# A change to a kernel

A Trainium2 kernel in raw Bass. Each change is traced through the code before it is run; then its result is given, and at the end why.

## The inputs

From the reference program:

~~~python
D_MODEL = 1024
BATCH = 1
SEQ = 512
DEPTH = 1
HG_HEADS = 4
HG_HEAD_K = 128
HG_HEAD_V = 128
HG_KEY = HG_HEADS * HG_HEAD_K
HG_VAL = HG_HEADS * HG_HEAD_V
GLA_HEADS = 4
GLA_HEAD_K = 64
GLA_HEAD_V = 128
GLA_KEY = GLA_HEADS * GLA_HEAD_K
GLA_VAL = GLA_HEADS * GLA_HEAD_V
GLA_GATE_RANK = 16
GLA_GATE_NORMALIZER = 16.0
MIX_WIDTH = HG_VAL + GLA_VAL
IN_SPLITS = (HG_KEY, HG_KEY, HG_VAL, HG_VAL, GLA_KEY, GLA_KEY, GLA_VAL, GLA_GATE_RANK, GLA_VAL)
IN_WIDTH = sum(IN_SPLITS)
CHUNK = 64
PEER_HEADS = 8
PEER_N_KEYS = 128
PEER_N_EXPERTS = PEER_N_KEYS * PEER_N_KEYS
PEER_QUERY_DIM = 256
PEER_HALF = PEER_QUERY_DIM // 2
PEER_TOPK = 16
PEER_BLOCK = 128
EPS = 1e-6
D_MIX = D_MODEL
HEAD_DIM = 64
RET_WIDTH = D_MIX // 2
SB_WIDTH = D_MIX - RET_WIDTH
N_RET_HEADS = RET_WIDTH // HEAD_DIM
N_SB_HEADS = SB_WIDTH // HEAD_DIM
RET_CHUNK = 128
SB_BLOCK = 128
ROPE_BASE = 10000.0
IN_COLS = 4 * RET_WIDTH + 3 * SB_WIDTH
N_KEYS = 128
N_EXPERTS = N_KEYS * N_KEYS
def setup_inputs(seed=0):
    out = dict(first_inputs(seed))
    for name, value in second_inputs(seed + 1).items():
        if name != "x":
            out[name + "_2"] = value
    return out
def setup_inputs(seed=0):
    import zlib
    import numpy as np
    out = dict(_drawn_inputs(seed))
    spreads = {}
    factors = {'hg_lower_logits': 3.486,
     'hg_norm_g': 2.736,
     'sb_q_gain_2': 2.977,
     'sb_k_gain_2': 3.081,
     'gla_norm_g': 3.164,
     'norm2_g': 2.691}
    for name, (base, spread) in spreads.items():
        noise = np.random.default_rng([zlib.crc32(name.encode()), seed]).standard_normal(out[name].shape)
        drawn = base * np.exp(spread * noise) if base else spread * noise
        out[name] = __import__('jax').numpy.asarray(drawn.astype(out[name].dtype))
    for name, factor in factors.items():
        out[name] = (out[name] * factor).astype(out[name].dtype)
    return out
~~~

## The kernel

This version passes the check below. Parts that the changes do not touch are left out, as marked.

~~~python
from contextlib import ExitStack
import numpy as np
import concourse.bass as bass
from concourse import mybir
F32 = mybir.dt.float32
U32 = mybir.dt.uint32
I32 = mybir.dt.int32
ALU = mybir.AluOpType
ACT = mybir.ActivationFunctionType
AX_X = mybir.AxisListType.X
P = 128
D = 1024
KC = D // P
SEQ = 512
NT = SEQ // P
SEC = 512
CHUNK = 64
NCH = SEQ // CHUNK
EPS = 1e-6
NH, TOPK, NKEY = 8, 16, 128
SLOTS = NH * TOPK
RING = 4
GATHERED = (0, 1)
DENSE = (2, 3)
ND = len(DENSE) * P
QUARTERS = 4
QA = NKEY // QUARTERS
BODIES = NH
BLOCKS = QA // BODIES
UV = 4
BATCH = 4
BATCHES = ND // BATCH // BODIES
STEP_GROUPS = len(GATHERED) * (NH * TOPK // RING) // (QUARTERS * BODIES)
AHEAD = 4
GROUPS = SLOTS // RING
IN_TILE = (64, 32, 16, 8, 4, 2, 1)
NLEV = len(IN_TILE) + 1
NEG = -3.0e38
TWO_PI = 6.283185307179586
ROUND = 12582912.0
# ... lines 41 to 59 left out
def by_scalar(batch):
    return batch % 4 != 3
class Chain:
    def __init__(self, eng, sem):
        self.eng, self.sem, self.n = eng, sem, 0
    def restart(self):
        self.eng.sem_clear(self.sem)
        self.n = 0
    def __call__(self, ins, lag=0):
        self.n += 1
        ins.then_inc(self.sem, 1)
        if self.n > lag:
            self.eng.wait_ge(self.sem, self.n - lag)
class Seen:
    def __init__(self, eng):
        self.eng, self.n = eng, {}
    def next(self, sem, by=1):
        self.n[sem.name] = self.n.get(sem.name, 0) + by
        self.eng.wait_ge(sem, self.n[sem.name])
def build(nc, a, out, mod_dram, two_pi):
    with ExitStack() as ctx:
        def sb(name, cols, dt=F32):
            return ctx.enter_context(nc.sbuf_tensor(name, [P, cols], dt))[:, :]
        def sem(name):
            return ctx.enter_context(nc.semaphore(name))
        psum = ctx.enter_context(nc.psum_tensor("psum", [P, 8 * 512], F32))[:, :]
        ps = [psum[:, n * 512:(n + 1) * 512] for n in range(8)]
        x = sb("x", NT * D).rearrange("p (t d) -> p t d", t=NT)
        hn = sb("hn", NT * D).rearrange("p (t d) -> p t d", t=NT)
# ... lines 89 to 93 left out
        modm = sb("mod", 6 * D)
        mod = modm.rearrange("p (r d) -> p r d", r=6)
        rows = sb("rows", 3 * D).rearrange("p (r d) -> p r d", r=3)
        tmp = sb("tmp", 12 * 256)
        srow = sb("srow", 1024)
# ... lines 99 to 101 left out
        def part(base, at_kib, kib, dt=F32):
            v = base[:, int(at_kib * 256):int((at_kib + kib) * 256)]
            return v if dt == F32 else v.bitcast(dt)
# ... lines 105 to 109 left out
        NQK = len(IN_TILE) + 2
# ... lines 111 to 134 left out
        gates = [part(big, 32 - 32 * b, 32) for b in range(2)]
        ub = [part(modm, 4 * b, 4).rearrange("p (k n) -> p k n", k=KC) for b in range(UV)]
        vb = [rows[:, 0, :], rows[:, 1, :], srow, part(tmp, 0, 4)]
        zero_row = modm[0:1, 4096:4608]
        iaT, nibT, gT = [hT[:, n, 0:ND] for n in range(3)]
        zg = [hT[:, 3 + n, 0:ND] for n in range(4)]
        ga = [hT[:, 7, b * 128:(b + 1) * 128].rearrange("p (t a) -> p t a", t=BATCH) for b in range(2)]
        hits = [part(lev_, 2 * b, 2) for b in range(2)]
        y = ysum = part(tmp, 8, 4)
        bv = [part(tmp, 0.5 * t, 0.5) for t in range(NT)]
        bp = [part(tmp, 2 + 0.5 * t, 0.5, U32) for t in range(NT)]
        pai = part(modm, 17, 0.5, U32)
        paf, ia, ib, idf = [part(modm, 17.5 + 0.5 * n, 0.5) for n in range(4)]
        idx = part(tmp, 4, 2, U32)
        gate = part(tmp, 6, 2)
        rqT, rkT, sqT, skT = [part(big, 8 * n, 8).rearrange("p (g n) -> p g n", g=4) for n in range(4)]
        rv = part(big, 32, 8).rearrange("p (t n) -> p t n", t=NT)
        sv = part(big, 40, 8).rearrange("p (t n) -> p t n", t=NT)
        rg = part(big, 48, 8).rearrange("p (t n) -> p t n", t=NT)
        dec = [part(big, 56 + 2 * b, 2) for b in range(2)]
        sin = part(big, 60, 0.5).rearrange("p (t n) -> p t n", t=NT)
        nsin = part(big, 60.5, 0.5).rearrange("p (t n) -> p t n", t=NT)
        cos = part(big, 61, 0.5).rearrange("p (t n) -> p t n", t=NT)
        ang = part(big, 61.5, 0.5).rearrange("p (t n) -> p t n", t=NT)
        turn = part(big, 62, 0.5).rearrange("p (t n) -> p t n", t=NT)
        rt = [part(tmp, 2 * n, 2) for n in range(2)]
        sq = part(tmp, 4, 2)
        t3 = part(tmp, 6, 2)
        ab = [part(tmp, 2 * n, 2) for n in range(2)]
        stay = [part(big, 8 * n, 8).rearrange("p (j n) -> p j n", j=NT) for n in range(2)]
        scr = part(tmp, 8, 4)
        pos = small[:, 200:204].bitcast(I32)
        posf = small[:, 204:208]
        freq = small[:, 208:240]
        iota = small[:, 240:256]
        ss = small[:, 0:32]
        var = small[:, 32:64]
        std = small[:, 64:96]
        rs = small[:, 96:128]
        nt_ = small[:, 128:160]
        a8, g8, c8 = [small[:, n:n + RING] for n in (160, 168, 176)]
        i8 = [small[:, 184 + 8 * b:184 + 8 * b + RING].bitcast(U32) for b in range(2)]
        ccol = sb("ccol", 64)
# ... lines 178 to 183 left out
        sticks = lev_[:, 0:3 * P].rearrange("p (m n) -> p m n", m=3)
        ada_b = [srow[0:1, 512:1024], tmp[0:1, 8 * 256:10 * 256]]
        mod_row = [rows[0:1, 2, 0:SEC], tmp[0:1, 10 * 256:12 * 256]]
        ones = sb("ones", P)
        c_top, c_dve, c_act, c_pool = sem("choice_step"), sem("dve_step"), sem("act_step"), sem("pool_step")
# ... lines 189 to 191 left out
        keys_in = sem("keys_landed")
        row_in = sem("rows_landed")
        w_landed = [sem(f"w_landed{s}") for s in range(2)]
        dec_in = [sem(f"decay_landed{s}") for s in range(2)]
# ... lines 196 to 199 left out
        tr_free = [sem(f"transposed_read{b}") for b in range(2)]
        src_ready = sem("to_transpose")
        ss_done = sem("squares_ready")
        var_ready = sem("variance_ready")
        std_ready = sem("deviation_ready")
        act_to_dve = sem("act_to_dve")
        dve_to_act = sem("dve_to_act")
        x_ready = sem("x_ready")
        ex_sub = sem("exponents_ready")
# ... lines 209 to 215 left out
        pv_done = sem("values_summed")
        pv_used = sem("values_read")
        low_done = sem("low_rank_done")
        low_copied = sem("low_rank_copied")
        low_used = sem("low_rank_read")
        sc_done = sem("keys_scored")
        sc_used = sem("key_scores_copied")
        top_ready = sem("experts_chosen")
        u_in = [sem(f"u_landed{b}") for b in range(RING)]
        v_in = [sem(f"v_landed{b}") for b in range(RING)]
        u_free, v_free = sem("u_slots_free"), sem("v_slots_free")
        act_in, act_out, c8_ready = sem("gelu_wanted"), sem("gelu_ready"), sem("weights_of_group_ready")
        ada_done = sem("modulation_done")
        ada_copied = sem("modulation_copied")
        ada_stored = sem("modulation_stored")
        mod_in = sem("modulation_landed")
        z_done = sem("sticks_scored")
        z_used = sem("sticks_read")
        ln_ready = sem("softplus_ready")
        sp_ready = sem("stays_ready")
        ar_done = sem("stick_logs_summed")
        w_exp = sem("weights_raised")
        wt_ready = sem("weights_ready")
        picks_ready = sem("dense_picks_ready")
        picks_turned = sem("dense_picks_turned")
        picks_copied = sem("dense_picks_copied")
        all_chosen = sem("all_experts_chosen")
        ub_in = [sem(f"u_block_landed{b}") for b in range(UV)]
# ... lines 244 to 251 left out
        def cols(w, k):
            return [(w, s * SEC) for s in range(k)]
# ... lines 254 to 260 left out
        before = [sum(outputs[:n]) for n in range(len(order) + 1)]
# ... lines 262 to 267 left out
        def _(sp):
            def load_section(n):
                w, at = order[n]
                if n >= 2:
                    if n - 2 in ada_at:
                        sp.wait_ge(ada_done, ada_at.index(n - 2) + 1)
                    else:
                        sp.wait_ge(pj_done, before[n - 1])
                sp.dma_start(wsec[n % 2], w[:, at:at + SEC].rearrange("(k p) n -> p k n", p=P)).then_inc(w_landed[n % 2], 16)
            def expert_blocks(layer):
                sp.wait_ge(all_chosen, layer + 1)
                with sp.Fori(0, NKEY // UV) as i:
                    for b in range(UV):
                        at = layer * NKEY + AHEAD + 1 - UV + b
                        sp.wait_ge(blk_done, i * UV + at)
                        sp.dma_start(ub[b], layer_uT[layer][:, bass.ds(i * (UV * D) + b * D, D)]
                                     .rearrange("p (k n) -> p k n", k=KC)).then_inc(ub_in[b], 16)
                        sp.wait_ge(blk_summed, i * UV + at)
                        sp.dma_start(vb[b], layer_v[layer][bass.ds(i * (UV * P) + b * P, P), :]).then_inc(vb_in[b], 16)
            for t in range(NT):
                sp.dma_start(x[:, t, :], a["x"][t * P:(t + 1) * P, :]).then_inc(x_in, 16)
            sp.dma_start(rows[:, 0, :], a["norm1_g"].partition_broadcast(P)).then_inc(row_in, 16)
            sp.dma_start(ident, a["c_ident"]).then_inc(cst_in, 16)
            sp.dma_start(levels, a["c_levels"]).then_inc(cst_in, 16)
# ... lines 292 to 297 left out
            with nc.allow_non_contiguous_dma(reason="a few hundred values, one to a partition"):
# ... lines 299 to 301 left out
                sp.dma_start(pos, a["positions_2"].rearrange("(t p) -> p t", p=P)).then_inc(cst_in, 16)
            sp.dma_start(srow[:, 0:128], a["hg_norm_g"].partition_broadcast(P)).then_inc(cst_in, 16)
            sp.dma_start(srow[:, 128:256], a["gla_norm_g"].partition_broadcast(P)).then_inc(cst_in, 16)
            sp.dma_start(rows[:, 1, :], a["norm2_g"].partition_broadcast(P)).then_inc(row_in, 16)
            def modulation(n):
                if n:
                    sp.wait_ge(ada_done, n)
                sp.dma_start(ada_b[n // NH], a["ada_b_2"][None, n * SEC:(n + 1) * SEC]).then_inc(ada_row_in, 16)
                if ada_at[n] + 2 < 25:
                    load_section(ada_at[n] + 2)
                sp.wait_ge(ada_copied, n + 1)
                sp.dma_start(mod_dram[:, n * SEC:(n + 1) * SEC], mod_row[n // NH]).then_inc(ada_stored, 16)
            for n in range(9):
                load_section(n)
            sp.wait_ge(low_done, 2)
            for n in range(NH):
                modulation(n)
            sp.wait_ge(pv_used, 8)
            sp.wait_ge(ada_stored, 16 * NH)
            sp.dma_start(keysT, layer_keys[0].rearrange("d (m n) -> d m n", m=16)).then_inc(keys_in, 16)
            sp.dma_start(rows[:, 2, :], a["norm_f_g"].partition_broadcast(P)).then_inc(keys_in, 16)
            for n in range(17, 23):
                load_section(n)
            sp.wait_ge(src_ready, 2 * NT)
            for n in range(NH, 12):
                modulation(n)
            sp.wait_ge(ada_stored, 16 * 12)
            expert_blocks(0)
            sp.wait_ge(dense_done, 1)
            sp.wait_ge(v_free, RING + len(GATHERED) * SLOTS)
            sp.dma_start(modm, mod_dram[0, :].partition_broadcast(P)).then_inc(mod_in, 16)
            load_section(25)
            load_section(26)
            sp.wait_ge(src_ready, 3 * NT)
            sp.dma_start(rows[:, 0, :], a["norm1_gain_2"].partition_broadcast(P)).then_inc(row_in, 16)
            sp.dma_start(rows[:, 1, :], a["norm2_gain_2"].partition_broadcast(P)).then_inc(row_in, 16)
            sp.dma_start(srow[:, 0:512], a["ret_norm_gain_2"].partition_broadcast(P)).then_inc(row_in, 16)
            sp.dma_start(srow[:, 512:576], a["sb_q_gain_2"].partition_broadcast(P)).then_inc(row_in, 16)
            sp.dma_start(srow[:, 576:640], a["sb_k_gain_2"].partition_broadcast(P)).then_inc(row_in, 16)
            sp.dma_start(srow[:, 640:704], a["sb_out_gain_2"].partition_broadcast(P)).then_inc(row_in, 16)
            sp.dma_start(lev_[:, 0:3 * P], a["c_sticks"]).then_inc(row_in, 16)
            for n in range(27, 32):
                load_section(n)
            for h in range(8):
                if h >= 2:
                    sp.wait_ge(wt_ready, NT * (h - 1))
                else:
# ... lines 349 to 351 left out
            load_section(33)
            sp.wait_ge(pv_used, 8 + 16)
            sp.dma_start(keysT, layer_keys[1].rearrange("d (m n) -> d m n", m=16)).then_inc(keys_in, 16)
            for n in range(34, 38):
# ... lines 356 to 365 left out
            def next_bank():
                n = n_out[0]
                n_out[0] += 1
                if n >= 2:
                    pe.wait_ge(pj_free[n % 2], n // 2)
                return ps[n % 2]
            def section():
                n = n_sec[0]
                n_sec[0] += 1
                pe.wait_ge(w_landed[n % 2], 16 * (n // 2 + 1))
                return wsec[n % 2]
            def project_tokens():
                w = section()
                for t in range(NT):
                    bank = next_bank()
                    for k in range(KC):
                        last = nc.tensor.matmul(bank, hT[:, k, t * P:(t + 1) * P], w[:, k, :], start=k == 0, stop=k == KC - 1)
                    last.then_inc(pj_done, 1)
            def project_columns():
                w = section()
                for c in range(SEC // P):
                    bank = next_bank()
                    for k in range(KC):
                        last = nc.tensor.matmul(bank, w[:, k, c * P:(c + 1) * P], hT[:, k, :], start=k == 0, stop=k == KC - 1)
                    last.then_inc(pj_done, 1)
            def transpose4(blocks):
                n = n_tr[0]
                n_tr[0] += 1
                if n >= 2:
                    pe.wait_ge(tr_free[n % 2], n // 2)
                for b, s in enumerate(blocks):
                    last = nc.tensor.transpose(ps[2 + n % 2][:, b * P:(b + 1) * P], s, ident)
                last.then_inc(tr_done, 1)
            def transposes_read():
                for b in range(2):
                    pe.wait_ge(tr_free[b], n_tr[0] // 2)
            def transpose_tokens():
                for t in range(NT):
                    seen.next(src_ready)
                    for b in range(2):
                        transpose4([hn[:, t, (4 * b + c) * P:(4 * b + c + 1) * P] for c in range(4)])
                transposes_read()
            def queries(layer):
                pe.wait_ge(keys_in, 16 * (2 + layer))
                def scores_of(m):
                    n = n_out[0] - 1 if m < 15 else n_out[0]
                    n -= 1
                    pe.wait_ge(pj_free[n % 2], n // 2 + 1)
                    if m >= 4:
                        pe.wait_ge(sc_used, 16 * layer + m - 3)
                    for t in range(NT):
                        last = nc.tensor.matmul(ps[4 + m % 4][:, t * P:(t + 1) * P], qst[m % 2][:, t * P:(t + 1) * P],
                                                keysT[:, m, :], start=True, stop=True)
                    last.then_inc(sc_done, 1)
# ... lines 420 to 438 left out
                def held(s, value):
                    pe.wait_ge(picks_copied, turned)
                    pe.wait_ge(s, value)
# ... lines 442 to 457 left out
                def block_in(e, i):
                    at = layer * NKEY + e
                    held(ub_in[e % UV], i * (BLOCKS // UV * 16) + (16 * (at // UV) + 16))
                    held(blk_gelu, i * BLOCKS + (at + AHEAD - 1))
                    for k in range(KC):
                        last = nc.tensor.matmul(ps[4 + e % 2][:, 0:ND], ub[e % UV][:, k, :], hT[:, k, ND:SEQ],
                                                start=k == 0, stop=k == KC - 1)
                    last.then_inc(blk_done, 1)
                def block_out(e, i):
                    at = layer * NKEY + e
                    held(vb_in[e % UV], i * (BLOCKS // UV * 16) + (16 * (at // UV) + 16))
                    held(blk_ready, i * BLOCKS + (at + 1))
                    for n in range(len(DENSE)):
                        for c in range(2):
                            last = nc.tensor.matmul(y_dense[n][:, c * 512:(c + 1) * 512], zg[e % 4][:, n * P:(n + 1) * P],
                                                    vb[e % UV][:, c * 512:(c + 1) * 512], start=False, stop=False)
                    last.then_inc(blk_summed, 1)
# ... lines 475 to 482 left out
                def step_(q, i, last_step=False):
                    for j in range(BLOCKS):
                        e = q * QA + j
                        if not (last_step and j >= BLOCKS - 2):
                            block_in(e + 2, i)
                        block_out(e, i)
                        if q + 1 < QUARTERS:
                            spread_batch(q + 1, i, 2 * j)
                            spread_batch(q + 1, i, 2 * j + 1)
# ... lines 492 to 540 left out
            def values(h, st, v_of, width, first=False):
                if not first:
                    seen.next(pv_used)
                for t in range(NT):
                    for j in range(t + 1):
                        last = nc.tensor.matmul(ps[0][:, t * width:(t + 1) * width], st[:, j, t * P:(t + 1) * P], v_of(j),
                                                start=j == 0, stop=j == t)
                last.then_inc(pv_done, 1)
            def values1(h):
                pe.wait_ge(st_ready, (h + 1) * NT)
                pe.wait_ge(far_copied, h + 1)
                m, c = (0, h) if h < 4 else (1, h - 4)
                values(h, st1[h % 2], lambda j: v1[:, m, j, c * P:(c + 1) * P], P, first=h == 0)
            def modulation(n):
                if n in (0, NH):
                    pe.wait_ge(pj_free[1], n_out[0] // 2)
                w = section()
                if n >= 1:
                    pe.wait_ge(ada_copied, n)
                for k in range(KC):
                    nc.tensor.matmul(ps[1][0:1, :], ccol[:, KC + k:KC + k + 1], w[:, k, :], start=k == 0, stop=False)
                seen.next(ada_row_in, 16)
                nc.tensor.matmul(ps[1][0:1, :], ones[0:1, 0:1], ada_b[n // NH], start=False, stop=True).then_inc(ada_done, 1)
# ... lines 564 to 584 left out
            def project_and_turn():
                w = section()
                for t in range(NT):
                    bank = next_bank()
                    for k in range(KC):
                        last = nc.tensor.matmul(bank, hT[:, k, t * P:(t + 1) * P], w[:, k, :], start=k == 0, stop=k == KC - 1)
                    last.then_inc(pj_done, 1)
                    if t:
                        turn_one()
                turn_one()
            n_turn = [0]
            def turn_one():
                r = rt[n_turn[0] % 2]
                n_turn[0] += 1
                seen.next(src_ready)
                transpose4([r[:, c * P:(c + 1) * P] for c in range(4)])
# ... lines 601 to 623 left out
            def score(h, j, bank, start, stop):
                prt = heads[h % 2]
                return nc.tensor.matmul(bank[:, 0:SEQ - j * P], skT[prt, h // 2, j * P:(j + 1) * P],
                                        sqT[prt, h // 2, j * P:SEQ], start=start, stop=stop)
# ... lines 628 to 656 left out
        def _(act):
            seen, step, steps = Seen(act), Chain(act, c_act), Chain(act, c_spread)
            n_out, n_tr = [0], [0]
            def projected():
                n = n_out[0]
                n_out[0] += 1
                act.wait_ge(pj_done, n + 1)
                return ps[n % 2], pj_free[n % 2]
            def skip(k):
                n_out[0] += k
            def turned(dst):
                n = n_tr[0]
                n_tr[0] += 1
                act.wait_ge(tr_done, n + 1)
                nc.scalar.activation(dst, ps[2 + n % 2].rearrange("p (c n) -> p c n", c=4), ACT.Copy).then_inc(tr_free[n % 2], 1)
            def turn_tokens():
                for t in range(NT):
                    for b in range(2):
                        turned(hT[:, 4 * b:4 * b + 4, t * P:(t + 1) * P])
            def root(n):
                seen.next(var_ready)
                nc.scalar.activation(std[:, 0:n], var[:, 0:n], ACT.Sqrt).then_inc(std_ready, 1)
            def squares(t):
                nc.scalar.activation(hn[:, t, :], x[:, t, :], ACT.Square, accum_out=ss[:, t:t + 1]).then_inc(ss_done, 1)
            def head_out(h, width, at, done):
                act.wait_ge(pv_done, done)
                nc.scalar.activation(hn[:, :, at + h * width:at + (h + 1) * width],
                                     ps[0][:, 0:NT * width].rearrange("p (t n) -> p t n", t=NT), ACT.Copy).then_inc(pv_used, 1)
            for t in range(NT):
                act.wait_ge(x_in, 16 * NT)
# ... lines 687 to 725 left out
            def modulation(n):
                act.wait_ge(ada_done, n + 1)
                if n:
                    act.wait_ge(ada_stored, 16 * n)
                nc.scalar.activation(mod_row[n // NH], ps[1][0:1, :], ACT.Copy).then_inc(ada_copied, 1)
# ... lines 731 to 744 left out
                        act.wait_ge(pv_done, h - 1)
                    st = st1[h % 2]
                    nc.scalar.activation(st[:, 0:2, 256:512], ps[2].rearrange("p (j n) -> p j n", j=2), ACT.Copy)
                    nc.scalar.activation(st[:, 0, P:2 * P], ps[3][:, 0:P], ACT.Copy)
                    nc.scalar.activation(st[:, 2, 3 * P:4 * P], ps[3][:, P:2 * P], ACT.Copy).then_inc(far_copied, 1)
                    if h >= 1:
                        head_out(h - 1, P, 0, h)
                    h += 1
            modulation(7)
            head_out(7, P, 0, 8)
            act.wait_ge(pv_used, 8)
            def squares_of_heads(n):
                for t in range(NT):
                    if n == 16:
                        seen.next(dve_to_act)
                    nc.scalar.activation(scr, hn[:, t, :], ACT.Square).then_inc(ss_done, 1)
                    root(n)
            def mixed_to_queries(layer):
                turn_tokens()
                skip(2 * NT)
                for t in range(NT):
                    n = n_out[0] - NT + t
                    act.wait_ge(pj_free[n % 2], n // 2 + 1)
                    squares(t)
                root(NT)
                turn_tokens()
            squares_of_heads(8)
            mixed_to_queries(0)
            def queries(layer):
                for m in range(16):
                    bank, free = projected()
                    if m >= 2:
                        act.wait_ge(sc_done, 16 * layer + m - 1)
                    nc.scalar.activation(qst[m % 2], bank, ACT.Copy).then_inc(free, 1)
            def gate_exp(t):
                seen.next(dve_to_act)
                nc.scalar.activation(gate[:, t * SLOTS:(t + 1) * SLOTS], gate[:, t * SLOTS:(t + 1) * SLOTS], ACT.Exp)\
                    .then_inc(act_to_dve, 1)
# ... lines 783 to 792 left out
                def held(s, value):
                    act.wait_ge(picks_copied, layer + 1)
                    act.wait_ge(s, value)
                def step_picks(q, i):
                    steps.restart()
                    steps(nc.scalar.activation(picks[:, 2, :], nibT[:, bass.ds(i * (BATCH * BATCHES), BATCH * BATCHES)], ACT.Copy))
# ... lines 799 to 812 left out
                def block_gelu(e, i):
                    at = layer * NKEY + e
                    held(blk_summed, i * BLOCKS + (at + 1))
                    held(blk_done, i * BLOCKS + (at + AHEAD + 1))
                    nc.scalar.activation(zg[e % 4], ps[4 + e % 2][:, 0:ND], ACT.Gelu).then_inc(blk_gelu, 1)
                def group_gelu(g, i):
                    act.wait_ge(act_in, i * STEP_GROUPS + (g + 1))
                    nc.scalar.activation(g8, a8, ACT.Gelu).then_inc(act_out, 1)
# ... lines 821 to 828 left out
                def step_(q, i, last_step=False):
                    if q + 1 < QUARTERS:
                        step_picks(q + 1, i)
                    for j in range(BLOCKS):
                        e = q * QA + j
                        if not (last_step and j >= BLOCKS - 2):
                            block_gelu(e + 2, i)
                        if q + 1 < QUARTERS:
                            spread_batch(q + 1, i, 2 * j)
                            spread_batch(q + 1, i, 2 * j + 1)
                        if j % 2 == 0:
                            group_gelu((layer * QUARTERS + q) * BODIES * STEP_GROUPS + j // 2, i)
# ... lines 841 to 876 left out
            for t in range(NT):
                bank, free = projected()
                nc.scalar.activation(rg[:, t, :], bank, ACT.Silu).then_inc(free, 1)
            for dst in (sqT, skT):
                for t in range(NT):
                    bank, free = projected()
                    nc.scalar.activation(sq, bank, ACT.Square).then_inc(ss_done, 1)
                    root(8)
                    if t:
# ... lines 886 to 913 left out
            head_out(7, 64, 512, 8 + 8 + 8)
            act.wait_ge(pv_used, 8 + 16)
            squares_of_heads(16)
            mixed_to_queries(1)
# ... lines 918 to 920 left out
        def _(dve):
            seen, step, chosen, spreads = Seen(dve), Chain(dve, c_dve), Chain(dve, c_top), Chain(dve, c_picks)
            n_out = [0]
            tt, ts, stt = nc.vector.tensor_tensor, nc.vector.tensor_scalar, nc.vector.scalar_tensor_tensor
            def spread(v, shape):
                while len(v.shape) < len(shape):
                    v = v.unsqueeze(len(v.shape))
                return v.to_broadcast(shape)
            def projected():
                n = n_out[0]
                n_out[0] += 1
                dve.wait_ge(pj_done, n + 1)
                return ps[n % 2], pj_free[n % 2], n // 2 + 1
            def skip(k):
                n_out[0] += k
            def rstd(n, count):
                ts(var[:, 0:n], ss[:, 0:n], 1.0 / count, EPS, ALU.mult, ALU.add).then_inc(var_ready, 1)
                seen.next(var_ready)
                seen.next(std_ready)
                step(nc.vector.reciprocal(rs[:, 0:n], std[:, 0:n]))
                step(tt(nt_[:, 0:n], rs[:, 0:n], rs[:, 0:n], ALU.mult))
                step(tt(nt_[:, 0:n], nt_[:, 0:n], var[:, 0:n], ALU.mult))
                step(ts(nt_[:, 0:n], nt_[:, 0:n], -0.5, 1.5, ALU.mult, ALU.add))
                step(tt(rs[:, 0:n], rs[:, 0:n], nt_[:, 0:n], ALU.mult))
            def normed(gain, shift=None):
                seen.next(ss_done, NT)
                rstd(NT, D)
                for t in range(NT):
                    last = stt(hn[:, t, :], x[:, t, :], rs[:, t:t + 1], gain, ALU.mult, ALU.mult)
                    if shift is not None:
                        step(last)
                        last = tt(hn[:, t, :], hn[:, t, :], shift, ALU.add)
                    last.then_inc(src_ready, 1)
            step(nc.vector.memset(ones, 1.0))
            dve.wait_ge(row_in, 32)
            normed(rows[:, 0, :])
            seen.next(act_to_dve)
            dve.wait_ge(cst_in, 16 * 14)
            step(tt(lb3[:, 2, :], lb3[:, 0, :], lb3[:, 1, :], ALU.max))
            step(tt(lb3[:, 0, :], lb3[:, 0, :], lb3[:, 2, :], ALU.subtract))
            tt(lb3[:, 1, :], lb3[:, 1, :], lb3[:, 2, :], ALU.subtract).then_inc(dve_to_act, 1)
            seen.next(act_to_dve)
            step(tt(lb3[:, 4, :], lb3[:, 4, :], lb3[:, 3, :], ALU.add))
# ... lines 964 to 967 left out
            for c in range(4):
                n = 4 + c
                dve.wait_ge(pj_free[n % 2], n // 2 + 1)
                step(ts(cum[:, c, :], kT[:, c, :], lb3[:, 5, c:c + 1], lb3[:, 4, c:c + 1], ALU.mult, ALU.add))
                ts(kT[:, c, :], cum[:, c, :], -1.0, 1.0, ALU.mult, ALU.add).then_inc(dve_to_act, 1)
            for c in range(4):
                seen.next(act_to_dve)
                step(nc.vector.tensor_tensor_scan(cum[:, c, :], reset, qk[c], 0.0, ALU.mult, ALU.add))
            for c in range(2):
                dve.wait_ge(low_done, 2)
                ts(cum[:, 4 + c, :], ps[5 + c], bg[:, c:c + 1], None, ALU.add).then_inc(dve_to_act, 1)
            for c in range(2):
                seen.next(act_to_dve)
# ... lines 981 to 985 left out
            T = tot.rearrange("p (g m c) -> p (g m) c", g=6, c=4)
# ... lines 987 to 1001 left out
            FAR = (64, 128, 256)
            spans = (256, 128) + IN_TILE
            assert len(spans) == NQK and spans[2] == 64
            def halves(v, s):
                w = v.rearrange("p (m r s) -> p m r s", r=2, s=s)
                return w[:, :, 0, :], w[:, :, 1, :]
# ... lines 1008 to 1025 left out
            def decayed(g, l, e):
                seen.next(ex_done)
                (ee, eo), (qe, qo) = halves(e, spans[l]), halves(qk[l], spans[l])
                tt(qe, ee, halves(kT[:, g, :], spans[l])[0], ALU.mult)
                tt(qo, eo, halves(qT[:, g, :], spans[l])[1], ALU.mult).then_inc(qk_ready, 1)
            h = 0
            for g in range(6):
# ... lines 1033 to 1040 left out
                for _ in range(1 if g < 4 else 2):
                    for t in range(NT):
# ... lines 1043 to 1048 left out
                            dve.wait_ge(st_ready, n)
                        tt(mk, psum[:, b * 512:(b + 2) * 512], levels, ALU.mult).then_inc(lev_used, 1)
                        dve.wait_ge(lev_used, n + 1)
                        nc.vector.tensor_reduce(st1[h % 2][:, t, t * P:(t + 1) * P], mk.rearrange("p (l i) -> p i l", l=NLEV),
                                                AX_X, ALU.add).then_inc(st_ready, 1)
                    h += 1
            def by_head(v, n, width):
                return v.rearrange("p (h n) -> p h n", n=width), [P, n, width]
            dve.wait_ge(pv_used, 8)
            for t in range(NT):
                hv, shape = by_head(hn[:, t, :], 8, P)
                seen.next(ss_done)
                step(nc.vector.tensor_reduce(ss[:, 0:8], by_head(scr, 8, P)[0], AX_X, ALU.add))
                rstd(8, P)
                step(tt(hv, hv, spread(rs[:, 0:8], shape), ALU.mult))
                for m in range(2):
                    half = hn[:, t, m * 512:(m + 1) * 512]
                    g = srow[:, m * P:(m + 1) * P].unsqueeze(1).to_broadcast([P, 4, P])
                    step(tt(by_head(half, 4, P)[0], by_head(half, 4, P)[0], g, ALU.mult))
                    last = tt(half, half, sg1[:, m, t, :], ALU.mult)
                last.then_inc(src_ready, 1)
            skip(24)
            assert n_out[0] == before[7], (n_out, before[7])
            for s in range(2):
                for t in range(NT):
                    bank, free, _ = projected()
                    xs = x[:, t, s * SEC:(s + 1) * SEC]
                    tt(xs, xs, bank, ALU.add).then_inc(free, 1)
            normed(rows[:, 1, :])
            def peer(layer):
                skip(16)
# ... lines 1080 to 1095 left out
                def step_picks(q, i):
                    spreads.restart()
                    spreads(nc.vector.tensor_copy(picks[:, 0, :], iaT[:, bass.ds(i * (BATCH * BATCHES), BATCH * BATCHES)]))
                    if q == 0:
                        spreads(nc.vector.tensor_copy(picks[:, 3, :], nibT[:, bass.ds(i * (BATCH * BATCHES), BATCH * BATCHES)]))
                    spreads(nc.vector.tensor_copy(picks[:, 1, :], gT[:, bass.ds(i * (BATCH * BATCHES), BATCH * BATCHES)]))
# ... lines 1102 to 1119 left out
                        def between():
                            b = next(batches, None)
                            if b is not None:
                                spread_batch(0, h + n * (BODIES // 2), b, not by_scalar(b))
# ... lines 1124 to 1128 left out
                def weigh_block(q, j, i):
                    at = layer * NKEY + q * QA + j
                    dve.wait_ge(blk_gelu, i * BLOCKS + (at + AHEAD + 1))
                    z = zg[j % 4]
                    tt(z, z, gates[q % 2][:, bass.ds(i * (BLOCKS * ND) + j * ND, ND)], ALU.mult).then_inc(blk_ready, 1)
# ... lines 1134 to 1144 left out
                            def meanwhile(j):
                                weigh_block(q, j, i)
                                if q + 1 < QUARTERS:
                                    spread_batch(q + 1, i, 2 * j)
                                    spread_batch(q + 1, i, 2 * j + 1)
# ... lines 1150 to 1156 left out
            def top16(step, rows_, between):
# ... lines 1158 to 1170 left out
                between()
            def head_experts(t, h, step, between=lambda: None):
                step(nc.vector.tensor_copy(stage.rearrange("p s n -> p (s n)"), s_all[:, bass.ds(h * 512 + t * 2048, 512)]))
                between()
# ... lines 1175 to 1188 left out
            def dve_all(step):
                step.eng.wait_ge(step.sem, step.n)
            def numbers_and_gates(t):
# ... lines 1192 to 1196 left out
                gt3 = gt.rearrange("p (h k) -> p h k", k=TOPK)
                nc.vector.tensor_copy(gt, bv[t]).then_inc(dve_to_act, 1)
                for m, dst in ((0, ia), (1, ib)):
                    if m == 0:
# ... lines 1201 to 1214 left out
            def group(layer, t, at, i, meanwhile):
                base = (layer * len(GATHERED) + t) * GROUPS + at
                for b in range(RING):
                    dve.wait_ge(u_in[b], i * (16 * STEP_GROUPS) + 16 * (base + 1))
                    nc.vector.tensor_tensor_reduce(out=ur[b], in0=ur[b], in1=hn[:, t, :], scale=1.0, scalar=0.0,
                                                   op0=ALU.mult, op1=ALU.add, accum_out=a8[:, b:b + 1])\
                        .then_inc(u_free, 1)
# ... lines 1222 to 1228 left out
                for b in range(RING):
                    dve.wait_ge(v_in[b], i * (16 * STEP_GROUPS) + 16 * (base + 1))
                    stt(y, vr[b], c8[:, b:b + 1], y, ALU.mult, ALU.add).then_inc(v_free, 1)
                    dve.wait_ge(v_free, i * (RING * STEP_GROUPS) + (RING * (base + 1) + b + 1))
            def finish_tile(layer, t, y):
                if layer == 0:
                    tt(x[:, t, :], x[:, t, :], y, ALU.add).then_inc(x_ready, 1)
                    dve.wait_ge(x_ready, t + 1)
                    seen.next(ss_done)
                    if t:
                        step(nc.vector.tensor_copy(ss[:, 0:1], ss[:, t:t + 1]))
                    rstd(1, D)
                    step(stt(x[:, t, :], x[:, t, :], rs[:, 0:1], rows[:, 2, :], ALU.mult, ALU.mult))
                else:
                    step(tt(ysum, y, mod[:, 5, :], ALU.mult))
                    tt(x[:, t, :], x[:, t, :], ysum, ALU.add).then_inc(out_ready, 1)
                    dve.wait_ge(out_ready, t + 1)
            dve.sem_inc(u_free, RING)
            dve.sem_inc(v_free, RING)
            peer(0)
            dve.sem_inc(dve_to_act, 1)
            dve.wait_ge(row_in, 16 * 9)
            dve.wait_ge(mod_in, 16)
            step(stt(rows[:, 0, :], mod[:, 1, :], 1.0, rows[:, 0, :], ALU.add, ALU.mult))
            step(stt(rows[:, 1, :], mod[:, 4, :], 1.0, rows[:, 1, :], ALU.add, ALU.mult))
            step(ts(srow[:, 512:576], srow[:, 512:576], 64 ** -0.5, None, ALU.mult))
            normed(rows[:, 0, :], mod[:, 0, :])
            step(nc.vector.tensor_copy(posf, pos))
            for t in range(NT):
                step(ts(ang[:, t, :], freq, posf[:, t:t + 1], None, ALU.mult))
            step(ts(turn, ang, 1.0 / TWO_PI, ROUND, ALU.mult, ALU.add))
            step(ts(turn, turn, -ROUND, None, ALU.add))
            for c in two_pi:
                step(stt(ang, turn, -c, ang, ALU.mult, ALU.add))
            ts(ang, ang, 3.1415925, -3.1415925, ALU.min, ALU.max).then_inc(dve_to_act, 1)
            seen.next(act_to_dve)
            step(ts(nsin, sin, -1.0, None, ALU.mult))
            seen.next(act_to_dve)
            step(tt(cos, cos, cos, ALU.mult))
            step(ts(cos, cos, -2.0, 1.0, ALU.mult, ALU.add))
            n_rt = 0
            for m in range(2):
                for t in range(NT):
                    bank, free, count = projected()
                    if n_rt >= 2:
                        dve.wait_ge(tr_done, 32 + n_rt - 1)
                    dve.wait_ge(src_ready, 4 * NT + n_rt)
                    r = rt[n_rt % 2]
                    n_rt += 1
                    r4, b4, t4 = [v.rearrange("p (h r n) -> p h r n", h=8, r=2) for v in (r, bank, t3)]
                    tt(r4, b4, cos[:, t, :].unsqueeze(1).unsqueeze(1).to_broadcast([P, 8, 2, 32]), ALU.mult)
                    tt(t4[:, :, 0, :], b4[:, :, 1, :], nsin[:, t, :].unsqueeze(1).to_broadcast([P, 8, 32]), ALU.mult)
                    tt(t4[:, :, 1, :], b4[:, :, 0, :], sin[:, t, :].unsqueeze(1).to_broadcast([P, 8, 32]), ALU.mult)\
                        .then_inc(free, 1)
                    dve.wait_ge(free, count)
                    tt(r, r, t3, ALU.add).then_inc(src_ready, 1)
            skip(2 * NT)
            for m in range(2):
                for t in range(NT):
                    bank, free, count = projected()
                    seen.next(ss_done)
                    step(nc.vector.tensor_reduce(ss[:, 0:8], by_head(sq, 8, 64)[0], AX_X, ALU.add))
                    rstd(8, 64)
                    dve.wait_ge(tr_done, 32 + n_rt - 1)
                    dve.wait_ge(src_ready, 4 * NT + n_rt)
                    r = rt[n_rt % 2]
                    n_rt += 1
                    r3, shape = by_head(r, 8, 64)
                    tt(r3, by_head(bank, 8, 64)[0], spread(rs[:, 0:8], shape), ALU.mult).then_inc(free, 1)
                    dve.wait_ge(free, count)
                    g = srow[:, 512 + 64 * m:576 + 64 * m].unsqueeze(1).to_broadcast(shape)
                    tt(r3, r3, g, ALU.mult).then_inc(src_ready, 1)
            skip(NT)
            for h in range(8):
                dve.wait_ge(dec_in[h % 2], 16 * (h // 2 + 1))
                if h >= 2:
                    dve.wait_ge(pv_done, 8 + h - 1)
                for j in range(NT):
                    n = h * NT + j
                    dve.wait_ge(z_done, n + 1)
                    wd = SEQ - j * P
                    tt(st1[h % 2][:, j, j * P:SEQ], ps[4 + n % 4][:, 0:wd], dec[h % 2][:, 0:wd], ALU.mult).then_inc(wt_ready, 1)
            for n in range(8 * NT + 1):
                if n < 8 * NT:
                    h, j = n // NT, NT - 1 - n % NT
                    wd = SEQ - j * P
                    dve.wait_ge(ln_ready, n + 1)
                    if j == NT - 1:
                        if h >= 2:
                            dve.wait_ge(ar_done, NT * (h - 1))
                        else:
                            dve.wait_ge(z_done, 8 * NT + 1)
                    sv_ = stay[h % 2][:, j, j * P:SEQ]
                    stt(sv_, ps[4 + n % 2][:, 0:wd], 0.0, ab[n % 2][:, 0:wd], ALU.max, ALU.add).then_inc(z_used, 1)
                    dve.wait_ge(z_used, n + 1)
                    sv_ = stay[h % 2][:, j, j * P:(j + 1) * P]
                    tt(sv_, sv_, sticks[:, 2, :], ALU.mult).then_inc(sp_ready, 1)
                if n >= 1:
                    h, j = (n - 1) // NT, NT - 1 - (n - 1) % NT
                    dve.wait_ge(w_exp, n)
                    wv = st1[h % 2][:, j, j * P:(j + 1) * P]
                    tt(wv, wv, sticks[:, 2, :], ALU.mult).then_inc(wt_ready, 1)
            dve.wait_ge(pv_used, 8 + 16)
            for t in range(NT):
                hv, shape = by_head(hn[:, t, :], 16, 64)
                rv_, rshape = by_head(hn[:, t, 0:512], 8, 64)
                step(nc.vector.tensor_reduce(ss[:, 16:24], rv_, AX_X, ALU.add))
                step(ts(ss[:, 16:24], ss[:, 16:24], 1.0 / 64, None, ALU.mult))
                tt(rv_, rv_, spread(ss[:, 16:24], rshape), ALU.subtract).then_inc(dve_to_act, 1)
                seen.next(ss_done)
                step(nc.vector.tensor_reduce(ss[:, 0:16], by_head(scr, 16, 64)[0], AX_X, ALU.add))
                rstd(16, 64)
                step(tt(hv, hv, spread(rs[:, 0:16], shape), ALU.mult))
                step(tt(hn[:, t, 0:512], hn[:, t, 0:512], srow[:, 0:512], ALU.mult))
                tt(hn[:, t, 0:512], hn[:, t, 0:512], rg[:, t, :], ALU.mult)
                sh, sshape = by_head(hn[:, t, 512:1024], 8, 64)
                tt(sh, sh, srow[:, 640:704].unsqueeze(1).to_broadcast(sshape), ALU.mult).then_inc(src_ready, 1)
            for s in range(2):
                for t in range(NT):
                    bank, free, count = projected()
                    cs = slice(s * SEC, (s + 1) * SEC)
                    step(tt(t3, bank, mod[:, 2, cs], ALU.mult))
                    tt(x[:, t, cs], x[:, t, cs], t3, ALU.add).then_inc(free, 1)
                    dve.wait_ge(free, count)
            normed(rows[:, 1, :], mod[:, 3, :])
            peer(1)
        @block.gpsimd
# ... lines 1356 to 1377 left out
_INPUTS = ["x", "norm1_g", "w_in", "hg_lower_logits", "hg_norm_g", "gla_w_gate_up", "gla_b_gate", "gla_norm_g", "w_out",
# ... lines 1379 to 1381 left out
def kernel(**inputs):
# ... lines 1383 to 1397 left out
    aps = {k: nc.dram_tensor(f"in_{k}", v.shape, mybir.dt.from_np(v.dtype), kind="ExternalInput").ap() for k, v in data.items()}
    out = nc.dram_tensor("out_y", (SEQ, D), F32, kind="ExternalOutput").ap()
    mod_dram = nc.dram_tensor("modulation", (1, 6 * D), F32, kind="Internal").ap()
# ... lines 1401 to 1404 left out
~~~

## The check

Each version is built for the chip and then run in the instruction-level simulator with its race detector on. The run must end, and the outputs must be finite and agree with the reference within bounds. A version can fail by a data race, a semaphore race, a deadlock, NaN or inf, wrong values, a read of memory that it has not written, or a refusal by the build. The simulator fills memory that was never written with NaN and refuses most reads of bytes that still belong to an earlier tile. The race detector takes semaphore waits and drains, with what follows from them, as order. Queue order serves between TensorE's matmuls and transposes, except in the row-tile case below; on another engine it does not order a compute instruction's write after an earlier compute instruction's read, whatever the distance. It also counts as data races, when nothing orders them, two engines on one PSUM bank and 32-partition quadrant, reads included; two matmuls from different row tiles of one tiling mode into one bank and quadrant; and two Pool instructions in which different Q7 cores both read or both write the same 16 partitions, the cores being counted from each operand's start partition. A wait on an engine's compute instruction covers its earlier compute instructions. Most reads of SBUF or PSUM bytes last written under another tensor's name are refused, padding included.

## Change 1, to the kernel above

~~~diff
--- before.py
+++ after.py
@@ -162,7 +162,7 @@
         t3 = part(tmp, 6, 2)
         ab = [part(tmp, 2 * n, 2) for n in range(2)]
         stay = [part(big, 8 * n, 8).rearrange("p (j n) -> p j n", j=NT) for n in range(2)]
-        scr = part(tmp, 8, 4)
+        scr = [part(tmp, 8 - 4 * b, 4) for b in range(2)]
         pos = small[:, 200:204].bitcast(I32)
         posf = small[:, 204:208]
         freq = small[:, 208:240]
@@ -228,6 +228,7 @@
         ada_done = sem("modulation_done")
         ada_copied = sem("modulation_copied")
         ada_stored = sem("modulation_stored")
+        first_in = sem("first_shift_scale_and_gain_landed")
         mod_in = sem("modulation_landed")
         z_done = sem("sticks_scored")
         z_used = sem("sticks_read")
@@ -328,12 +329,12 @@
             sp.wait_ge(ada_stored, 16 * 12)
             expert_blocks(0)
             sp.wait_ge(dense_done, 1)
+            sp.dma_start(modm[:, 0:2 * D], mod_dram[0, 0:2 * D].partition_broadcast(P)).then_inc(first_in, 16)
+            sp.dma_start(rows[:, 0, :], a["norm1_gain_2"].partition_broadcast(P)).then_inc(first_in, 16)
             sp.wait_ge(v_free, RING + len(GATHERED) * SLOTS)
-            sp.dma_start(modm, mod_dram[0, :].partition_broadcast(P)).then_inc(mod_in, 16)
             load_section(25)
             load_section(26)
-            sp.wait_ge(src_ready, 3 * NT)
-            sp.dma_start(rows[:, 0, :], a["norm1_gain_2"].partition_broadcast(P)).then_inc(row_in, 16)
+            sp.dma_start(modm[:, 2 * D:], mod_dram[0, 2 * D:].partition_broadcast(P)).then_inc(mod_in, 16)
             sp.dma_start(rows[:, 1, :], a["norm2_gain_2"].partition_broadcast(P)).then_inc(row_in, 16)
             sp.dma_start(srow[:, 0:512], a["ret_norm_gain_2"].partition_broadcast(P)).then_inc(row_in, 16)
             sp.dma_start(srow[:, 512:576], a["sb_q_gain_2"].partition_broadcast(P)).then_inc(row_in, 16)
@@ -754,11 +755,13 @@
             head_out(7, P, 0, 8)
             act.wait_ge(pv_used, 8)
             def squares_of_heads(n):
-                for t in range(NT):
-                    if n == 16:
-                        seen.next(dve_to_act)
-                    nc.scalar.activation(scr, hn[:, t, :], ACT.Square).then_inc(ss_done, 1)
-                    root(n)
+                for t in range(NT + 1):
+                    if t < NT:
+                        if n == 16:
+                            seen.next(dve_to_act)
+                        nc.scalar.activation(scr[t % 2], hn[:, t, :], ACT.Square).then_inc(ss_done, 1)
+                    if t:
+                        root(n)
             def mixed_to_queries(layer):
                 turn_tokens()
                 skip(2 * NT)
@@ -1058,7 +1061,7 @@
             for t in range(NT):
                 hv, shape = by_head(hn[:, t, :], 8, P)
                 seen.next(ss_done)
-                step(nc.vector.tensor_reduce(ss[:, 0:8], by_head(scr, 8, P)[0], AX_X, ALU.add))
+                step(nc.vector.tensor_reduce(ss[:, 0:8], by_head(scr[t % 2], 8, P)[0], AX_X, ALU.add))
                 rstd(8, P)
                 step(tt(hv, hv, spread(rs[:, 0:8], shape), ALU.mult))
                 for m in range(2):
@@ -1247,11 +1250,8 @@
             dve.sem_inc(v_free, RING)
             peer(0)
             dve.sem_inc(dve_to_act, 1)
-            dve.wait_ge(row_in, 16 * 9)
-            dve.wait_ge(mod_in, 16)
+            dve.wait_ge(first_in, 32)
             step(stt(rows[:, 0, :], mod[:, 1, :], 1.0, rows[:, 0, :], ALU.add, ALU.mult))
-            step(stt(rows[:, 1, :], mod[:, 4, :], 1.0, rows[:, 1, :], ALU.add, ALU.mult))
-            step(ts(srow[:, 512:576], srow[:, 512:576], 64 ** -0.5, None, ALU.mult))
             normed(rows[:, 0, :], mod[:, 0, :])
             step(nc.vector.tensor_copy(posf, pos))
             for t in range(NT):
@@ -1265,6 +1265,10 @@
             step(ts(nsin, sin, -1.0, None, ALU.mult))
             seen.next(act_to_dve)
             step(tt(cos, cos, cos, ALU.mult))
+            dve.wait_ge(row_in, 16 * 8)
+            dve.wait_ge(mod_in, 16)
+            step(stt(rows[:, 1, :], mod[:, 4, :], 1.0, rows[:, 1, :], ALU.add, ALU.mult))
+            step(ts(srow[:, 512:576], srow[:, 512:576], 64 ** -0.5, None, ALU.mult))
             step(ts(cos, cos, -2.0, 1.0, ALU.mult, ALU.add))
             n_rt = 0
             for m in range(2):
@@ -1308,7 +1312,16 @@
                     dve.wait_ge(z_done, n + 1)
                     wd = SEQ - j * P
                     tt(st1[h % 2][:, j, j * P:SEQ], ps[4 + n % 4][:, 0:wd], dec[h % 2][:, 0:wd], ALU.mult).then_inc(wt_ready, 1)
+            def centred(t):
+                rv_, rshape = by_head(hn[:, t, 0:512], 8, 64)
+                step(nc.vector.tensor_reduce(ss[:, 16:24], rv_, AX_X, ALU.add))
+                step(ts(ss[:, 16:24], ss[:, 16:24], 1.0 / 64, None, ALU.mult))
+                tt(rv_, rv_, spread(ss[:, 16:24], rshape), ALU.subtract).then_inc(dve_to_act, 1)
+                step(tt(rg[:, t, :], rg[:, t, :], srow[:, 0:512], ALU.mult))
             for n in range(8 * NT + 1):
+                if n % 8 == 5:
+                    dve.wait_ge(pv_used, 8 + 8)
+                    centred(n // 8)
                 if n < 8 * NT:
                     h, j = n // NT, NT - 1 - n % NT
                     wd = SEQ - j * P
@@ -1331,15 +1344,10 @@
             dve.wait_ge(pv_used, 8 + 16)
             for t in range(NT):
                 hv, shape = by_head(hn[:, t, :], 16, 64)
-                rv_, rshape = by_head(hn[:, t, 0:512], 8, 64)
-                step(nc.vector.tensor_reduce(ss[:, 16:24], rv_, AX_X, ALU.add))
-                step(ts(ss[:, 16:24], ss[:, 16:24], 1.0 / 64, None, ALU.mult))
-                tt(rv_, rv_, spread(ss[:, 16:24], rshape), ALU.subtract).then_inc(dve_to_act, 1)
                 seen.next(ss_done)
-                step(nc.vector.tensor_reduce(ss[:, 0:16], by_head(scr, 16, 64)[0], AX_X, ALU.add))
+                step(nc.vector.tensor_reduce(ss[:, 0:16], by_head(scr[t % 2], 16, 64)[0], AX_X, ALU.add))
                 rstd(16, 64)
                 step(tt(hv, hv, spread(rs[:, 0:16], shape), ALU.mult))
-                step(tt(hn[:, t, 0:512], hn[:, t, 0:512], srow[:, 0:512], ALU.mult))
                 tt(hn[:, t, 0:512], hn[:, t, 0:512], rg[:, t, :], ALU.mult)
                 sh, sshape = by_head(hn[:, t, 512:1024], 8, 64)
                 tt(sh, sh, srow[:, 640:704].unsqueeze(1).to_broadcast(sshape), ALU.mult).then_inc(src_ready, 1)
~~~

### Trace

1. The diff, hunk by hunk.
 - `scr` becomes two 4 KiB buffers: `scr[0]` = tmp 8–12 KiB, `scr[1]` = tmp 4–8 KiB.
 - New semaphore `first_in`.
 - SP: after `dense_done`, two loads (modm columns 0:2048, `rows[:, 0, :]`) on `first_in`. After `v_free`: sections 25 and 26, then modm 2048: on `mod_in`, then `rows[:, 1, :]` and srow loads. The wait `src_ready >= 3*NT` is removed.
 - ACT: `squares_of_heads` runs one square ahead of `root`.
 - DVE: first-layer reduce reads `scr[t % 2]`; waits split around the layer-2 norm; `row_in` target 9 becomes 8.
 - DVE: `centred(t)` moved into the stick loop at n = 5, 13, 21, 29, with `rg` multiplied by `srow[:, 0:512]`. The final loop loses those lines.

2. `row_in` counts. Increments: `rows[:, 0, :]` (norm1_g) and `rows[:, 1, :]` (norm2_g) give 32. The old later ones are rows 0, rows 1, four srow loads and sticks: 7, total 9. With rows 0 moved the total is 8, and `16 * 8` matches. `first_in` receives 32 in all, and the wait is 32, so every increment is needed.

3. What did `src_ready >= 3*NT` protect? Its count: the first `normed` gives 4, heads 8, the second `normed` 12. The SP wait at 3*NT is therefore met by the norm before `peer(0)`. The layer-2 norm gives 16. So the removed wait was already satisfied before the experts ran. It did order earlier reads of `rows[:, 1, :]` by the second norm. `dense_done`, after all expert blocks, depends on hT turned from hn of that norm, so the order remains by chain.

4. First loads after `dense_done`: do they overwrite bytes in use while the gathered experts still run? modm 0:2048 is 8 KiB; `ub` is `part(modm, 4 * b, 4)` for b = 0..3, covering 0–16 KiB, so the load takes `ub[0]` and `ub[1]`. `ub` readers are the `block_in` matmuls, followed by `dense_done`. `zero_row` is at columns 4096:4608, outside. `pai`, `paf` and the others lie at 17–19.5 KiB, outside. `rows[:, 0, :]` is `vb[0]`, read by `block_out` matmuls before the dense end. `dense_done`'s issuer lies in left-out lines; its name and SP's old use as the condition before overwriting modm support PE's end of the dense sum.

5. Could gathered tiles still use rows 0 or modm 0–8 KiB? `group` reads `ur[b]`, `vr[b]`, `hn` and `y`; `ur` and `vr` are defined in left-out lines. `finish_tile(0, ...)` reads `rows[:, 2, :]`, untouched. Names placed on modm in the printed lines are `mod`, `ub`, `zero_row`, `pai` and the index columns. Whether a ring slot sits in modm or rows is not printed. However, `ub` spans modm 0–16 KiB and `vb` takes rows 0 and 1 during the dense stretch, when step groups also run, so a ring slot there would collide in the passing version.

6. The DRAM source: `mod_dram` 0:2048 is covered by `ada_stored` 16*12, waited by SP before `expert_blocks(0)`. Good. `mod_dram[0, 2 * D:]` has 4096 columns and the destination `modm[:, 2 * D:]` has 4096. The second load covers 8–24 KiB, including `ub[2..3]` and `pai` through `idf`. DVE use of `pai` precedes the experts. `zero_row` is read by matmul that opens dense sums, before `dense_done`. It comes after the `v_free` wait as before.

7. rows 1 and srow loads after `v_free` >= RING + 2*SLOTS = 260. `vb[1]` and `vb[2]` = srow are read by PE before `dense_done`; first-layer srow gains were read long before. `lev_` is loaded with sticks at the same place; `hits` are in `lev_`, their readers inside the dense stretch, ordered by `dense_done`. Does anything after the experts in `peer(0)` read rows 1? `finish_tile` uses row 2 only.

8. `dve.wait_ge(first_in, 32)`, then `rows[:, 0, :]` and `mod[:, 0, :]`: mod rows 0 and 1 are exactly columns 0:2048. Later uses of rows 2 to 5 of mod, and of srow 512:576, come after the second wait, which stands before the rope loops. ACT's use of other srow bytes (`sb_out_gain` and so on) is on DVE in the printed lines. `sticks` are read at the stick loop, after `row_in`. PE also reads `sticks`; its gate is SP's `row_in` indirectly through later DVE increments. `rt`, from tmp 0–4 KiB, replaces `vb[3]` after `dense_done`. Fine.

9. `tmp` 4–8 KiB as `scr[1]` in layer 1. Other names there: `idx` (4–6), `gate` (6–8), `sq` (4–6), `t3` (6–8). First layer: `scr[1]` is written at t = 1 after `pv_used` 8; left-out names on tmp in mix1 (`mk` and similar) were possibly read by DVE. The first square, in old code, wrote 8–12 KiB, so 4–8 KiB needs its own look. `ada_b[1]` is tmp columns 2048:2560 (8–10 KiB) and `mod_row[1]` 2560:3072 (10–12), not 4–8. ACT's `pv_used` 8 is ACT's own; it follows `pv_done` 8, which follows PE's wait `st_ready >= 8*NT` = 32. Each `st_ready` increment is on the DVE reduce of `mk`, the last DVE work in mix1. PE waited for it, then ACT waited PE. So DVE's tmp use in mix1 is closed. Pool or PE uses there are not printed.

10. `scr` reuse in pairs. ACT order: sq0, sq1, root0, sq2, root1, sq3, root2, root3. sq2 rewrites `scr[0]`; root0's `var_ready` comes from `rstd` after `step(tensor_reduce)` on `scr[0]`, and ACT waits for it before sq2. sq3 follows root1, whose `var_ready` follows the reduce of `scr[1]`. Both closed. The `ss_done` counter: DVE waits for 1, 2, 3, 4 in turn from one engine in order.

11. Is there a deadlock in that order at n = 16? sq1 needs `dve_to_act` from `centred(1)`. Those increments now come in the stick loop, all before DVE's final loop, so none blocks. But `seen.next(dve_to_act)` is a count: other ACT waits on `dve_to_act` between centred and `squares_of_heads`? Increments in layer 2 up to `squares_of_heads(16)`: `dve.sem_inc`, `ang`, then centred four. ACT's left-out stick region shows no printed wait on it, and no other DVE increment is between, so the sequence of increments is unchanged. In `squares_of_heads(16)` targets are the same.

12. Stick-phase hazards. `hn[:, t, 0:512]` holds retention outputs, written by `head_out` with at = 0, width 64 for 8 heads; the sticks go at 512. Wait `pv_used >= 8 + 8` = 16: all eight retention heads are copied. Does ACT perform `head_out(7)` of retention without waiting for stick progress past n = 5? The ending line `head_out(7, 64, 512, 8 + 8 + 8)` shows heads copied one late in the stick phase. PE's `values` waits `pv_used` before each next values, so the retention copy 7 must precede the first stick values. If ACT placed retention head 7's copy only at the first stick head's end, DVE at n = 5 would stall ahead of `z_used` 6. ACT's place is in lines 886–913, left out. First stick head ends at n = 3 (`w_exp` 4), and DVE has issued n = 4 before centred. ACT may run at most to `ln_ready` 7 then. A copy at h = 1's start would be reached near n = 4..5; the choice n % 8 == 5 looks fitted but cannot be proved.

13. `centred` scratch: `ss[:, 16:24]`. ACT reads or writes `ss` in squares only through `accum_out`, not in this phase. `ab` is tmp 0–4 KiB, written by ACT; `scr[1]` at 4–8 KiB is clear of it. `t3` (6–8) was last read by DVE in rope; `sq` (4–6) was last read before `rt`. Layer-2 sq1 is after `pv_used` 24, ordered. `rg` is big 48–56 KiB; `stay` covers big 0–16. `rg` was written by ACT `Silu` with `free` increments; DVE ordering comes through the later `projected` sections it waited. DVE's `step` on `rg` multiplies before the next instruction. The subtract without `step`, incrementing `dve_to_act`, is followed by `step(rg)`, whose wait covers earlier ones.

14. Is the `rg` product equal? (hn·rs)·srow·rg against hn·rs·(rg·srow): same. `hn*rs` `step` precedes `hn*rg`. The square of the centred values uses 0:512 and 512:1024; at sq time `pv_used` 24 is awaited, and `dve_to_act` also. The layer-2 first statistic in `rstd` uses `ss[:, 0:16]`, not 16:24.

15. Section 25 and 26 order is unchanged relative to `v_free`. `load_section` waits on `pj_done` before[24], reached before the experts. SP then reaches mod and rows loads without any wait on DVE's norm, so `row_in`/`mod_in` arrive. No cycle.

16. Weighing: every printed hazard closes. The riskiest access is the early overwrite of `ub[0..1]` and `vb[0]` during the gathered tail, closed by `sp.wait_ge(dense_done, 1)`; next is `centred` at n = 5 against ACT's unseen copy of head 7. The forecast is a pass, with a stall there as the main remaining risk.

Verdict before the run: it passes the check (chance of passing: 75 in 100).

### Result

The version passed the check.

## Why change 1 passed

A near version failed with a semaphore race:

~~~text
SemaphoreRace: DVE (I-9897) waits for semaphore $109 rows_landed >= 48, which can be met by SP (I-250) (incremented it to 48) and also by SP (I-262) (incremented it to 144): on hardware the wait may pass after either.
~~~

From that version to this one:

~~~diff
--- before.py
+++ after.py
@@ -229,4 +229,5 @@
         ada_copied = sem("modulation_copied")
         ada_stored = sem("modulation_stored")
+        first_in = sem("first_shift_scale_and_gain_landed")
         mod_in = sem("modulation_landed")
         z_done = sem("sticks_scored")
@@ -329,6 +330,6 @@
             expert_blocks(0)
             sp.wait_ge(dense_done, 1)
-            sp.dma_start(modm[:, 0:2 * D], mod_dram[0, 0:2 * D].partition_broadcast(P)).then_inc(mod_in, 16)
-            sp.dma_start(rows[:, 0, :], a["norm1_gain_2"].partition_broadcast(P)).then_inc(row_in, 16)
+            sp.dma_start(modm[:, 0:2 * D], mod_dram[0, 0:2 * D].partition_broadcast(P)).then_inc(first_in, 16)
+            sp.dma_start(rows[:, 0, :], a["norm1_gain_2"].partition_broadcast(P)).then_inc(first_in, 16)
             sp.wait_ge(v_free, RING + len(GATHERED) * SLOTS)
             load_section(25)
@@ -1250,6 +1251,5 @@
             peer(0)
             dve.sem_inc(dve_to_act, 1)
-            dve.wait_ge(row_in, 16 * 3)
-            dve.wait_ge(mod_in, 16)
+            dve.wait_ge(first_in, 32)
             step(stt(rows[:, 0, :], mod[:, 1, :], 1.0, rows[:, 0, :], ALU.add, ALU.mult))
             normed(rows[:, 0, :], mod[:, 0, :])
@@ -1266,6 +1266,6 @@
             seen.next(act_to_dve)
             step(tt(cos, cos, cos, ALU.mult))
-            dve.wait_ge(row_in, 16 * 9)
-            dve.wait_ge(mod_in, 32)
+            dve.wait_ge(row_in, 16 * 8)
+            dve.wait_ge(mod_in, 16)
             step(stt(rows[:, 1, :], mod[:, 4, :], 1.0, rows[:, 1, :], ALU.add, ALU.mult))
             step(ts(srow[:, 512:576], srow[:, 512:576], 64 ** -0.5, None, ALU.mult))
~~~

The easiest place to break is the split of one late wait into an early and a late one. In the near version `rows[:, 0, :]` raised `row_in` to 48, while six later loads (rows 1, four srow loads, sticks) took it to 144. SP issues those after `v_free` without waiting for the DVE's early `row_in` wait. So `dve.wait_ge(row_in, 16 * 3)` could pass on increments of I-262 as well as I-250, which is the message's pair. `dve.wait_ge(mod_in, 16)` had the same form, since two modm loads brought `mod_in` to 32; the message does not name it.

Here both early loads go to `first_in`, and nothing else does: 2 × 16 = 32, awaited by `dve.wait_ge(first_in, 32)`. The late waits are also at full totals: `row_in` 2 + 6 = 8 loads, 128, and `mod_in` one load, 16.

The message reflects the checker's rule: an increment that a wait did not count must be ordered after the wait or after the increments that the wait counted. The Trainium skill's DMA page gives the chip's reason. A DMA's engines finish independently, so increments of a later DMA in flight can fill the count before the earlier one has landed. The near version was not run on a chip.

The trace in hindsight. The forecast was right. Step 2 decided it: `first_in` totals 32 and is awaited at 32. It did not test what an early wait on a shared semaphore would do.

Step 10, "DVE waits for 1, 2, 3, 4", is false: the first `normed` already took 4, so the waits are 5, 6, 7, 8; the pairing of buffers still holds. Step 15, "waits on `pj_done` before[24]", is likely false: sections 23 and 24 are loaded only through `ada_at`, so section 25 likely waits on `ada_done`; `ada_at` is left out.

Steps 4, 5, 9 and 12 rested on left-out lines. The pass settles for the simulator the doubts about ring slots, tmp 4–8 KiB and `pv_used` 16 in the stick loop.

To carry over. When one DMA wait is split into an early and a late one, check that every increment a wait does not count is ordered after that wait or after the increments that it counts. Otherwise the early group or the late group needs its own semaphore.
